# Ordering the first group's attention writes on the scalar engine after the cross-attention weight-fold stores

A Trainium2 kernel in raw Bass, reviewed for correctness before it was run.

## The reference

~~~python
import math
import jax, jax.numpy as jnp
from jax import lax
import numpy as np
D_MODEL = 1024
BATCH = 1
SEQ = 1024
DEPTH = 1
MEM_LEN = 256
MLA_HEADS = 8
QK_NOPE_DIM = 64
QK_ROPE_DIM = 32
V_HEAD_DIM = 64
Q_LORA_RANK = 384
KV_LORA_RANK = 256
MLA_OUT = MLA_HEADS * V_HEAD_DIM
CONV_GROUPS = 8
CONV_DIM = 512
CONV_WIDTH = 3
GROUP_DIM = 64
MIX_WIDTH = MLA_OUT + CONV_DIM
IN_PROJ_COLS = Q_LORA_RANK + KV_LORA_RANK + QK_ROPE_DIM + 3 * CONV_DIM
ROPE_THETA = 10000.0
Q_BLOCK = 128
X_HEADS = 4
X_HEAD_DIM = D_MODEL // X_HEADS
PEER_HEADS = 8
PEER_KEYS = 128
PEER_EXPERTS = PEER_KEYS * PEER_KEYS
PEER_QDIM = 128
PEER_TOPK = 16
PEER_BLOCK = 128
EPS = 1e-6
kernel_name = 'hybrid_mla_shortconv_memxattn_peer'
def rmsnorm(t, g):
    tf = t.astype(jnp.float32)
    tf = tf * lax.rsqrt(jnp.mean(tf * tf, axis=-1, keepdims=True) + EPS)
    return (tf * g.astype(jnp.float32)).astype(t.dtype)
def rope_tables(positions, dim, dtype):
    inv = ROPE_THETA ** (-jnp.arange(0, dim, 2, dtype=jnp.float32) / dim)
    ang = positions.astype(jnp.float32)[..., None] * inv
    return jnp.cos(ang).astype(dtype), jnp.sin(ang).astype(dtype)
def apply_rope(t, cos, sin):
    half = t.shape[-1] // 2
    t1, t2 = t[..., :half], t[..., half:]
    return jnp.concatenate([t1 * cos - t2 * sin, t2 * cos + t1 * sin], axis=-1)
def mla_branch(c_q, c_kv, k_rope_raw, cos, sin, g_q, w_uq, g_kv, w_ukv):
    B, S, _ = c_q.shape
    q = (rmsnorm(c_q, g_q) @ w_uq).reshape(B, S, MLA_HEADS, QK_NOPE_DIM + QK_ROPE_DIM)
    q_nope = q[..., :QK_NOPE_DIM]
    q_rope = apply_rope(q[..., QK_NOPE_DIM:], cos[:, :, None, :], sin[:, :, None, :])
    kv = (rmsnorm(c_kv, g_kv) @ w_ukv).reshape(B, S, MLA_HEADS, QK_NOPE_DIM + V_HEAD_DIM)
    k_nope = kv[..., :QK_NOPE_DIM]
    v = kv[..., QK_NOPE_DIM:]
    k_rope = apply_rope(k_rope_raw, cos, sin)
    scale = 1.0 / math.sqrt(QK_NOPE_DIM + QK_ROPE_DIM)
    kpos = jnp.arange(S)
    def block(i):
        start = i * Q_BLOCK
        qn = lax.dynamic_slice_in_dim(q_nope, start, Q_BLOCK, axis=1)
        qr = lax.dynamic_slice_in_dim(q_rope, start, Q_BLOCK, axis=1)
        s = (jnp.einsum('bqhd,bkhd->bhqk', qn, k_nope)
             + jnp.einsum('bqhd,bkd->bhqk', qr, k_rope)).astype(jnp.float32) * scale
        qpos = start + jnp.arange(Q_BLOCK)
        mask = kpos[None, :] <= qpos[:, None]
        s = jnp.where(mask[None, None], s, -jnp.inf)
        p = jax.nn.softmax(s, axis=-1).astype(v.dtype)
        return jnp.einsum('bhqk,bkhd->bqhd', p, v)
    o = lax.map(block, jnp.arange(S // Q_BLOCK))
    return jnp.transpose(o, (1, 0, 2, 3, 4)).reshape(B, S, MLA_OUT)
def short_conv_branch(gate_b, gate_c, hx, conv_w):
    z = gate_c * hx
    zc = lax.conv_general_dilated(
        z, conv_w[:, None, :].astype(z.dtype), window_strides=(1,),
        padding=[(CONV_WIDTH - 1, 0)], dimension_numbers=('NWC', 'WIO', 'NWC'),
        feature_group_count=CONV_DIM)
    return gate_b * zc
def mixer_block(xn, cos, sin, w_in, g_q, w_uq, g_kv, w_ukv, conv_w, g_out, w_o):
    B, S, _ = xn.shape
    proj = xn @ w_in
    o1 = Q_LORA_RANK
    o2 = o1 + KV_LORA_RANK
    o3 = o2 + QK_ROPE_DIM
    o4 = o3 + CONV_DIM
    o5 = o4 + CONV_DIM
    y_mla = mla_branch(proj[..., :o1], proj[..., o1:o2], proj[..., o2:o3],
                       cos, sin, g_q, w_uq, g_kv, w_ukv)
    y_conv = short_conv_branch(proj[..., o3:o4], proj[..., o4:o5], proj[..., o5:], conv_w)
    y = jnp.concatenate([y_mla, y_conv], axis=-1).reshape(B, S, MIX_WIDTH // GROUP_DIM, GROUP_DIM)
    y = rmsnorm(y, g_out.reshape(MIX_WIDTH // GROUP_DIM, GROUP_DIM)).reshape(B, S, MIX_WIDTH)
    return y @ w_o
def memory_xattn(hn, memn, w_xq, w_xkv, w_xo):
    B, S, D = hn.shape
    M = memn.shape[1]
    q = (hn @ w_xq).reshape(B, S, X_HEADS, X_HEAD_DIM)
    kv = (memn @ w_xkv).reshape(B, M, 2, X_HEADS, X_HEAD_DIM)
    k, v = kv[:, :, 0], kv[:, :, 1]
    s = jnp.einsum('bshd,bmhd->bhsm', q, k).astype(jnp.float32) / math.sqrt(X_HEAD_DIM)
    p = jax.nn.softmax(s, axis=-1).astype(v.dtype)
    o = jnp.einsum('bhsm,bmhd->bshd', p, v).reshape(B, S, D)
    return o @ w_xo
def peer_ffn(hn, w_pq, sub_keys, u_experts, v_experts):
    B, S, D = hn.shape
    T = B * S
    xt = hn.reshape(T, D)
    q = (xt @ w_pq).reshape(T, PEER_HEADS, 2, PEER_QDIM // 2)
    s = jnp.einsum('thcd,hcnd->thcn', q, sub_keys).astype(jnp.float32)
    s_top, i_top = lax.top_k(s, PEER_TOPK)
    cand_s = (s_top[:, :, 0, :, None] + s_top[:, :, 1, None, :]).reshape(T, PEER_HEADS, PEER_TOPK * PEER_TOPK)
    cand_i = (i_top[:, :, 0, :, None] * PEER_KEYS + i_top[:, :, 1, None, :]).reshape(T, PEER_HEADS, PEER_TOPK * PEER_TOPK)
    best_s, best_pos = lax.top_k(cand_s, PEER_TOPK)
    experts = jnp.take_along_axis(cand_i, best_pos, axis=-1)
    gates = jax.nn.softmax(best_s, axis=-1).astype(hn.dtype)
    nb = T // PEER_BLOCK
    def block(args):
        xb, eb, gb = args
        u_sel = jnp.take(u_experts, eb, axis=0)
        a = jax.nn.gelu(jnp.einsum('td,thkd->thk', xb, u_sel)) * gb
        v_sel = jnp.take(v_experts, eb, axis=0)
        return jnp.einsum('thk,thkd->td', a, v_sel)
    out = lax.map(block, (xt.reshape(nb, PEER_BLOCK, D),
                          experts.reshape(nb, PEER_BLOCK, PEER_HEADS, PEER_TOPK),
                          gates.reshape(nb, PEER_BLOCK, PEER_HEADS, PEER_TOPK)))
    return out.reshape(B, S, D)
def setup_inputs(seed: int = 0) -> dict:
    key = jax.random.key(seed)
    ks = iter(jax.random.split(key, 32))
    f32 = jnp.float32
    def nrm(shape, scale):
        return jax.random.normal(next(ks), shape, f32) * scale
    def gain(shape):
        return 1.0 + 0.02 * jax.random.normal(next(ks), shape, f32)
    L = DEPTH
    x = jax.random.normal(next(ks), (BATCH, SEQ, D_MODEL), f32)
    mem = jax.random.normal(next(ks), (BATCH, MEM_LEN, D_MODEL), f32)
    offs = jax.random.randint(next(ks), (BATCH, 1), 0, 1024, dtype=jnp.int32)
    positions = offs + jnp.arange(SEQ, dtype=jnp.int32)[None, :]
    return {
        'x': x,
        'mem': mem,
        'positions': positions,
        'g_mix': gain((L, D_MODEL)),
        'w_in': nrm((L, D_MODEL, IN_PROJ_COLS), D_MODEL ** -0.5),
        'g_q': gain((L, Q_LORA_RANK)),
        'w_uq': nrm((L, Q_LORA_RANK, MLA_HEADS * (QK_NOPE_DIM + QK_ROPE_DIM)), Q_LORA_RANK ** -0.5),
        'g_kv': gain((L, KV_LORA_RANK)),
        'w_ukv': nrm((L, KV_LORA_RANK, MLA_HEADS * (QK_NOPE_DIM + V_HEAD_DIM)), KV_LORA_RANK ** -0.5),
        'conv_w': nrm((L, CONV_WIDTH, CONV_DIM), CONV_WIDTH ** -0.5),
        'g_out': gain((L, MIX_WIDTH)),
        'w_o': nrm((L, MIX_WIDTH, D_MODEL), MIX_WIDTH ** -0.5),
        'g_x': gain((L, D_MODEL)),
        'g_mem': gain((L, D_MODEL)),
        'w_xq': nrm((L, D_MODEL, D_MODEL), D_MODEL ** -0.5),
        'w_xkv': nrm((L, D_MODEL, 2 * D_MODEL), D_MODEL ** -0.5),
        'w_xo': nrm((L, D_MODEL, D_MODEL), D_MODEL ** -0.5),
        'g_ffn': gain((L, D_MODEL)),
        'w_pq': nrm((L, D_MODEL, PEER_HEADS * PEER_QDIM), D_MODEL ** -0.5),
        'sub_keys': nrm((L, PEER_HEADS, 2, PEER_KEYS, PEER_QDIM // 2), (PEER_QDIM // 2) ** -0.5),
        'u_experts': nrm((L, PEER_EXPERTS, D_MODEL), D_MODEL ** -0.5),
        'v_experts': nrm((L, PEER_EXPERTS, D_MODEL), PEER_HEADS ** -0.5),
        'g_final': gain((D_MODEL,)),
    }
def reference(x, mem, positions, g_mix, w_in, g_q, w_uq, g_kv, w_ukv, conv_w, g_out, w_o,
              g_x, g_mem, w_xq, w_xkv, w_xo, g_ffn, w_pq, sub_keys, u_experts, v_experts, g_final):
    cos, sin = rope_tables(positions, QK_ROPE_DIM, x.dtype)
    h = x
    for l in range(DEPTH):
        h = h + mixer_block(rmsnorm(h, g_mix[l]), cos, sin, w_in[l], g_q[l], w_uq[l],
                            g_kv[l], w_ukv[l], conv_w[l], g_out[l], w_o[l])
        h = h + memory_xattn(rmsnorm(h, g_x[l]), rmsnorm(mem, g_mem[l]),
                             w_xq[l], w_xkv[l], w_xo[l])
        h = h + peer_ffn(rmsnorm(h, g_ffn[l]), w_pq[l], sub_keys[l], u_experts[l], v_experts[l])
    return rmsnorm(h, g_final)
_drawn_inputs = setup_inputs
def setup_inputs(seed=0):
    import zlib
    import numpy as np
    out = dict(_drawn_inputs(seed))
    spreads = {}
    factors = {'g_q': 3.173, 'g_out': 2.716, 'g_x': 8.0, 'g_mem': 8.0, 'g_ffn': 22.886, 'g_final': 7.96}
    for name, (base, spread) in spreads.items():
        noise = np.random.default_rng([zlib.crc32(name.encode()), seed]).standard_normal(out[name].shape)
        drawn = base * np.exp(spread * noise) if base else spread * noise
        out[name] = __import__('jax').numpy.asarray(drawn.astype(out[name].dtype))
    for name, factor in factors.items():
        out[name] = (out[name] * factor).astype(out[name].dtype)
    return out
~~~

## The kernel before

This version failed with a data race:

~~~text
RaceCondition: Single-core race (core 0)
WRITE(kT_84) without proper synchronization with prior op READ(fold0_86) that updates fold_stored0 to 64, but this WRITE only waited on fold_stored0 >= 48. The prior op is SDMA packets on HWDGE queue of Activation (qActDynamicHW) engines 0,1,2,3,4,5,6,7,8,9,10,11,12,13,14,15 (#6 on engine 0).
Prior Instruction I-5332 : ACT DMACopy wait:S[dve_out]>=22 out=[dt.float32@cross_b_set+262144:[[2048, 128], [1, 2048]]] in=[dt.float32@fold0_86_set:[[2048, 128], [1, 2048]]] queue=qActDynamicHW mode=Copy oob_is_err=True cce_op=AluOpType.bypass single_packet=False ant_dge_precooked=True  update:S[fold_stored0]+=16
Current Instruction I-5402 : ACT TensorCopy wait:S[bank_set]>=72 out=[dt.float32@kT_84_set:[[8192, 96], [1024, 4], [1, 128]]] in=[dt.float32@ps_set+2560:[[4096, 96], [1, 512]]]  update:S[act_out]++1
~~~

Parts that the change does not touch are left out, as marked.

~~~python
import math
from contextlib import ExitStack
import concourse.bass as bass
from concourse import mybir
F32 = mybir.dt.float32
BF16 = mybir.dt.bfloat16
U32 = mybir.dt.uint32
I32 = mybir.dt.int32
ALU = mybir.AluOpType
ACT = mybir.ActivationFunctionType
AX_X = mybir.AxisListType.X
P = 128
SEQ = 1024
D = 1024
KT = D // P
BLOCKS = SEQ // P
MEM = 256
HEADS = 8
NOPE, ROPE, VDIM = 64, 32, 64
HALF = ROPE // 2
QK = NOPE + ROPE
QRANK, KVRANK = 384, 256
QT, KVT = QRANK // P, KVRANK // P
LT = QT + KVT
CONV = 512
TAPS = 3
GROUPS, GDIM = 16, 64
XHEADS, XDIM = 4, 256
PHEADS, PKEYS, PDIM = 8, 128, 64
TOPK = 16
EXPERTS = PHEADS * TOPK
EPS = 1e-6
NEG = -1e30
LOWEST = -3e38
ROUNDER = 1.5 * 2 ** 23
TURN_PARTS = (6.28125, 0.0019350051879882812, 2 * math.pi - 6.28125 - 0.0019350051879882812)
PI_BELOW = 3.1415925
HALFC = 512
HB = 2
NG = BLOCKS // HB
GT = HB * P
HH = HB * HEADS
WRING = 3
WCHUNK = 2048
RING = 6
RECTS = [(0, 1, 16), (1, 1, 8), (2, 2, 5), (4, 4, 3), (8, 8, 1)]
CAND = sum(ni * nj for _, ni, nj in RECTS)
PB = 3
PASSES = 2
DENSE = PB * PASSES
GTOK = 4
SUB = 16
SUBS = PB * P // SUB
BATCHES = P // GTOK
G_JOBS = BATCHES + 1
JA = 3
GROUP = 8
GROUPS_N = PKEYS // GROUP
VRING = 6
URING = 7
RRING = 9
CHUNK = 2
LOAD_AT = 64
ROOM = {"xT": 1, "c": 3, "gc": 5, "hx": 5, "gb": 3, "qk": 6, "head": 2, "wo": 4, "ca": 4, "cb": 4, "pq": 5, "ps": 1}
TOPK_PIECE = 4
FOURTH_AT, FIFTH_AT = 44, 86
POOL_CONSTS = 25
LATENTS = [(0, 2), (2, 1), (3, 2)]
G_MIX, G_Q, G_KV, G_OUT, G_X, G_MEM = 0, KT, KT + QT, KT + QT + KVT, 2 * KT + QT + KVT, 3 * KT + QT + KVT
G_COLS = 4 * KT + QT + KVT
# ... lines 71 to 81 left out
C_CQ, C_CKVR, C_CONV, C_UQ, C_UKV, C_O, C_A, C_B, C_PQ, C_KEYS = 0, 2, 4, 10, 12, 13, 17, 21, 25, 29
CHUNKS = 30
FOLDS = [("kv", 0), ("kv", 1), ("a", 0), ("a", 1), ("kv", 2), ("kv", 3), ("b", 0), ("b", 1)]
FOLD_CHUNKS = 2 * len(FOLDS)
# ... lines 86 to 119 left out
JOBS = bank_jobs()
JOB = {(part, stage, i): n for n, (part, stage, i, _) in enumerate(JOBS)}
EMPTIER = [who for *_, who in JOBS]
COUNT = [EMPTIER[:n + 1].count(who) for n, who in enumerate(EMPTIER)]
# ... lines 124 to 137 left out
CHUNK_LAST = chunk_last_jobs()
KB = 1024
FIRST_BYTE = 16512
LAST_BYTE = 229344
def layer_kernel(nc, w, out):
    ctx = ExitStack()
    with ctx:
# ... lines 145 to 148 left out
        def sem(name):
            return ctx.enter_context(nc.semaphore(name))
        def dram(name, shape):
            return nc.dram_tensor(name, shape, F32, kind="Internal").ap()
# ... lines 153 to 209 left out
        T = at("T", 88.75, [P, KT, GT])
# ... lines 211 to 265 left out
        ps = ctx.enter_context(nc.psum_tensor("ps", [P, 8, HALFC], F32))
# ... lines 267 to 282 left out
        scaled_set = sem("scaled_set")
        fold_stored = [sem(f"fold_stored{s}") for s in range(2)]
        sq_set = sem("sq_set")
        latr_set = sem("latr_set")
# ... lines 287 to 365 left out
        def _(sp):
# ... lines 367 to 370 left out
            def loads(g, first, last):
                for c, (src, k, cols) in list(enumerate(block_chunks(w)))[first:last]:
                    if g == 0 and c == C_A:
                        for s in range(2):
                            sp.wait_ge(fold_stored[s], 16 * 2)
                    if g == 0 and c == C_B:
                        for s in range(2):
                            sp.wait_ge(fold_stored[s], 16 * 4)
                    load_chunk(chunk_no(g, c), src[k], cols)
            def load_x(g):
# ... lines 381 to 405 left out
                sp.dma_start(gts[:, no % 2].rearrange("p (s t) i -> p s (t i)", s=SUBS),
                             gd[p, :, :, n, :].rearrange("s j x -> j s x")).then_inc(gt_in[no % 2], 16)
            def dense(p):
                for e in range(VRING):
                    load_second(p, e)
                for s in range(2):
                    sp.wait_ge(gs_stored[s], 16 * (SUBS // 2) * (p + 1))
                load_weights(p, 0)
                load_weights(p, 1)
                for e in range(VRING, PKEYS):
                    load_second(p, e)
                    if e % GROUP == VRING - 1 and 1 < e // GROUP + 1 < GROUPS_N:
                        load_weights(p, e // GROUP + 1)
            for name, dst in (("gcol", gcol[:]), ("pos", posi[:])):
                sp.dma_start(dst, w[name]).then_inc(consts_in, 16)
            sp.dma_start(invf[:], w["inv_freq"].to_broadcast([P, HALF])).then_inc(consts_in, 16)
            sp.dma_start(memx[:], w["mem"].rearrange("(m p) d -> p m d", p=P)).then_inc(mem_in, 16)
            load_x(0)
            folds = {"kv": w["w_xkv"], "a": w["w_xqT"], "b": w["w_xo"]}
            for n, (kind, part) in enumerate(FOLDS):
                for q in range(2):
                    load_chunk(2 * n + q, folds[kind][2 * part + q], WCHUNK)
                if n == 1:
                    for k in range(TAPS):
                        sp.dma_start(convw[:, k, :], w["conv_w"][0, k * CONV:(k + 1) * CONV].rearrange("(m p) -> p m", p=P),
                                     allow_slow_non_contiguous=True).then_inc(taps_in, 16)
            for g in range(NG):
                front(g)
            for s in range(HB):
                sp.wait_ge(scores_out[s], 16 * NG)
            sp.wait_ge(h_parked, 16 * NG)
            sp.wait_ge(hn_parked, 16 * NG)
            sp.dma_start(g_fin[:], w["g_final"].to_broadcast([P, D])).then_inc(fin_in, 16)
            sp.dma_start(acc_s[:], h_park[0:PB].rearrange("b p d -> p b d")).then_inc(hs_in, 16)
            for p in range(PASSES):
                dense(p)
            sp.wait_ge(s_stored, 16 * PASSES)
            sp.wait_ge(r_stored, 16 * (BLOCKS - DENSE))
        @block.gpsimd
        def _(pool):
            done = [0]
            def made(ins):
                done[0] += 1
                ins.then_inc(pool_set, 1)
                pool.wait_ge(pool_set, done[0])
            made(pool.memset(ident[:], 0.0))
            made(pool.affine_select(out=ident[:], in_=ident[:], compare_op=ALU.not_equal, fill=1.0, base=0,
                                    pattern=[[-1, P]], channel_multiplier=1))
            made(pool.memset(bones[:], 0.0))
            made(pool.memset(mask[:], 0.0))
            made(pool.memset(ones[:], 1.0))
            made(pool.memset(zt[:], 0.0))
            for a, n, v in ((0, 1, 0.0), (1, 1, 16.0), (2, 1, 8.0), (3, 2, 5.0), (5, 4, 3.0), (9, 7, 1.0)):
                made(pool.memset(start_steps[:, a:a + n], v))
            made(pool.iota(ints[:], pattern=[[1, TOPK]], base=0, channel_multiplier=0))
            made(pool.tensor_copy(ranks[:], ints[:]))
            for k in range(2):
                made(pool.memset(bones[k * GDIM:(k + 1) * GDIM, k * GDIM:(k + 1) * GDIM], 1.0))
            made(pool.affine_select(out=mask[:], in_=mask[:], compare_op=ALU.is_ge, fill=NEG, base=0,
                                    pattern=[[-1, P]], channel_multiplier=1))
            for a, n, step, base in ((0, 3, 0, 0), (1, 1, 0, 16), (2, 2, 5, 24), (4, 4, 3, 34), (8, 8, 1, 46)):
                made(pool.iota(ints[:, a:a + n], pattern=[[step, n]], base=base, channel_multiplier=0))
            made(pool.tensor_copy(starts[:], ints[:]))
            wide = psc[:, 8, :].bitcast(U32)
            made(pool.iota(wide, pattern=[[1, PKEYS]], base=0, channel_multiplier=0))
            made(pool.tensor_copy(iota[:], wide))
            assert done[0] == POOL_CONSTS, done[0]
            def load_block(b):
                g = b // HB
                if b:
                    pool.wait_ge(idx_set, b)
                pool.wait_ge(scores_out[b % HB], 16 * (g + 1))
                pool.dma_start(psc[:].rearrange("p s n -> p (s n)"), pscores[b]).then_inc(psc_in, 16)
                if b >= 2:
                    pool.wait_ge(dot_set, (b - 1) * EXPERTS)
                pool.wait_ge(hn_parked, 16 * (g + 1))
                pool.dma_start(hnb[:, b % 2, :], hn_park[b]).then_inc(hn_in[b % 2], 16)
            load_block(0)
            for b in range(BLOCKS):
                pool.wait_ge(idx_set, b + 1)
                for k in range(EXPERTS):
                    if k == LOAD_AT and b + 1 < BLOCKS:
                        load_block(b + 1)
                    n = b * EXPERTS + k
                    where = bass.IndirectOffsetOnAxis(ap=idx[:, b, k:k + 1], axis=0)
                    if b < DENSE:
                        if n >= URING:
                            pool.wait_ge(dot_set, n - URING + 1)
                        pool.indirect_dma_start(out=urows[:, n % URING, :], out_offset=None, in_=half_rows[:, :],
                                                in_offset=where).then_inc(u_in[n % URING], 16)
                        continue
                    m = n - DENSE * EXPERTS
                    if m == 0:
                        for s in range(HB):
                            pool.wait_ge(scores_out[s], 16 * NG)
                    if m == 3:
                        pool.wait_ge(dot_set, DENSE * EXPERTS)
                    if m == 6:
                        for s in range(2):
                            pool.wait_ge(gs_stored[s], 16 * (SUBS // 2) * PASSES)
                    if m >= RRING:
                        pool.wait_ge(ax_set, m - RRING + 1)
                    pool.indirect_dma_start(out=rows[m % RRING][:], out_offset=None, in_=w["experts"][:, :],
                                            in_offset=where).then_inc(rows_in[m % RRING], 16)
        @block.scalar
        def _(act):
            def root(dst, src, width, times=1.0, bias=0):
                return act.activation(dst, src, ACT.Sqrt, bias=eps[:, bias:bias + 1], scale=times / width)
            def folds():
                for n, (kind, part) in enumerate(FOLDS):
                    if kind == "kv":
                        dst = (xkT, xvT)[part // 2]
                        k0 = 4 * (part % 2)
                        filled(act, "m", kind, 2 * part)
                        act.copy(dst[:, k0:k0 + 2, :], bank("m", kind, 2 * part).rearrange("p (k m) -> p k m", k=2))\
                            .then_inc(act_out, 1)
                        continue
                    for q in range(2):
                        stage = 2 * (part if kind == "a" else 2 + part) + q
                        c = 2 * part + q if kind == "a" else 2 * q + part
                        if stage >= 2:
                            act.wait_ge(fold_stored[q], 16 * (stage // 2))
                        for k in (0, 2):
                            i = 8 * part + 4 * q + k
                            filled(act, "m", kind, i)
                            gain = gcol[:, G_X + 4 * q + k:G_X + 4 * q + k + 1] if kind == "a" else 1.0
                            act.activation(fold[q][:, k, :], bank("m", kind, i), ACT.Copy, scale=gain).then_inc(act_out, 1)
                        emptied(act, "m", kind, 8 * part + 4 * q + 2)
                        emptied(act, "m", kind, 8 * part + 4 * q + 3)
                        act.dma_start(w["cross_" + kind][c], fold[q][:].rearrange("p k m -> p (k m)"))\
                            .then_inc(fold_stored[q], 16)
            def weights_out(b):
                p, first = b // PB, b * G_JOBS
                act.wait_ge(gate_in, b + 1)
                act.activation(gate[:, b, :], gate[:, b, :], ACT.Exp)
                act.wait_ge(dot_set, (b + 1) * EXPERTS)
                act.activation(dots[:, b % 4, :], dots[:, b % 4, :], ACT.Gelu_apprx_tanh).then_inc(val_in, 1)
                act.wait_ge(g_set, first + 1)
                act.copy(selT[:, b % 2].rearrange("p s t -> p (s t)"), ps[:, 6 + first % 2, 0:3 * P]).then_inc(g_out, 1)
                act.drain()
                yield
                def one_hots(k):
                    m = b * BATCHES + k
                    if m >= JA:
                        pm = m - JA
                        act.wait_ge(g_set, pm // BATCHES * G_JOBS + pm % BATCHES + 2)
                    for t in range(GTOK):
                        tok = k * GTOK + t
                        act.activation(onehot[:, m % JA, 0, t, :], iota[:], ACT.Abs, bias=selT[:, b % 2, 1, tok:tok + 1])
                    act.drain()
                    act.activation(onehot[:, m % JA, 0].rearrange("p t j -> p (t j)"),
                                   onehot[:, m % JA, 0].rearrange("p t j -> p (t j)"), ACT.Relu, bias=ones[:, 0:1],
                                   scale=-1.0).then_inc(j_set, 1)
                def evict(k):
                    n = first + 1 + k
                    sub = b % PB * (P // SUB) + k // (SUB // GTOK)
                    slot = sub % 2
                    t0 = k % (SUB // GTOK) * GTOK
                    if t0 == 0 and p * SUBS + sub >= 2:
                        act.wait_ge(gs_stored[slot], 16 * ((p * SUBS + sub) // 2))
                    act.wait_ge(g_set, n + 1)
                    act.copy(gates_s[:, slot, :, t0:t0 + GTOK, :].rearrange("p n t i -> p t n i"),
                             ps[:, 6 + n % 2, :].rearrange("p (t n i) -> p t n i", t=GTOK, n=GROUPS_N)).then_inc(g_out, 1)
                    if t0 + GTOK == SUB:
                        act.wait_ge(g_out, n + 1)
                        act.dma_start(gd[p, sub], gates_s[:, slot].rearrange("p n t i -> p n (t i)")).then_inc(gs_stored[slot], 16)
                for k in range(BATCHES):
                    one_hots(k)
                    if k:
                        evict(k - 1)
                    yield
                evict(BATCHES - 1)
            def front(g, work):
                act.wait_ge(x_in, 16 * (g + 1))
                for b in range(HB):
                    act.drain()
                    act.activation(junk[:], h[:, b, :], ACT.Square, accum_out=ss[:, b:b + 1])
                act.drain()
                root(std[:, 0:HB], ss[:, 0:HB], D).then_inc(root_set, 1)
                for i, (first, n) in enumerate(LATENTS):
                    filled(act, g, "c", i)
                    two = bank(g, "c", i)[:, 0:n * GT].rearrange("p (m t) -> p m t", m=n)
                    act.activation(sq[:, first:first + n, :], two, ACT.Square).then_inc(sq_set, 1)
                    for m in range(n):
                        ins = act.activation(lat[:, first + m, :], two[:, m, :], ACT.Copy,
                                             scale=gcol[:, G_Q + first + m:G_Q + first + m + 1])
                    ins.then_inc(act_out, 1)
                filled(act, g, "kr", 0)
                act.copy(krs[:].rearrange("p b r -> p (b r)"), bank(g, "kr", 0)[:, 0:HB * ROPE]).then_inc(act_out, 1)
                for i in range(2):
                    filled(act, g, "gc", i)
                    act.copy(gcb[:, 2 * i:2 * i + 2, :].rearrange("p m t -> p (m t)"), bank(g, "gc", i)).then_inc(act_out, 1)
                filled(act, g, "ss", 0)
                both = bank(g, "ss", 0)
                root(std[:, 4:4 + HB], both[:, 0:HB], QRANK, QK, 1)
                root(std[:, 4 + HB:4 + 2 * HB], both[:, HB:2 * HB], KVRANK).then_inc(act_out, 1)
                for i in range(2):
                    emptied(act, g, "gb", i)
                    act.activation(gsq[:, 2 * i:2 * i + 2, :], T2[:, 4 + 2 * i:6 + 2 * i, :], ACT.Square).then_inc(gsq_set, 1)
                act.wait_ge(latr_set, g + 1)
                for b in range(HB + 1):
                    if b < HB:
                        tile = qk[b % 2]
                        for s in range(2):
                            filled(act, g, "q", 2 * b + s)
                            act.activation(tile[:, 4 * s:4 * s + 4, :],
                                           bank(g, "q", 2 * b + s)[:, 0:QRANK].rearrange("p (h d) -> p h d", h=4),
                                           ACT.Copy, scale=rinv[:, 4 + b:5 + b]).then_inc(act_out, 1)
                        for s in range(2):
                            filled(act, g, "kv", 2 * b + s)
                            kv = bank(g, "kv", 2 * b + s).rearrange("p (h d) -> p h d", h=4)
                            act.activation(tile[:, HEADS + 4 * s:HEADS + 4 * s + 4, 0:NOPE], kv[:, :, 0:NOPE], ACT.Copy,
                                           scale=rinv[:, 4 + HB + b:5 + HB + b])
                            act.activation(vals[:, g * HB + b, s * 4 * VDIM:(s + 1) * 4 * VDIM]
                                           .rearrange("p (h d) -> p h d", h=4), kv[:, :, NOPE:], ACT.Copy,
                                           scale=rinv[:, 4 + HB + b:5 + HB + b]).then_inc(act_out, 1)
                        filled(act, g, "gss", b)
                        root(gsq[:, 2 * b:2 * b + 2, :].rearrange("p m t -> p (m t)"), bank(g, "gss", b), GDIM).then_inc(act_out, 1)
                    if b:
                        for s in range(2):
                            i = 2 * (b - 1) + s
                            filled(act, g, "qT", i)
                            act.copy(qT[:, 4 * s:4 * s + 4, tokens(b - 1)],
                                     bank(g, "qT", i)[0:QK, :].rearrange("p (h t) -> p h t", h=4)).then_inc(act_out, 1)
                        for s in range(2):
                            i = 2 * (b - 1) + s
                            filled(act, g, "kT", i)
                            first = (g * HB + b - 1) * P
                            act.copy(kT[:, 4 * s:4 * s + 4, first:first + P],
                                     bank(g, "kT", i)[0:QK, :].rearrange("p (h t) -> p h t", h=4)).then_inc(act_out, 1)
                def exps(i):
                    n = key_blocks(g, i) * P
                    act.wait_ge(max_set, g * HH + i + 1)
                    act.activation(probs[:, i % 3, 0:n], head_scores(i, n), ACT.Exp, bias=nmx[:, i % 4:i % 4 + 1],
                                   accum_out=rsum[:, i // HEADS, i % HEADS:i % HEADS + 1]).then_inc(prob_set, 1)
                def turned(i):
                    n = key_blocks(g, i) * P
                    m = min(n, HALFC)
                    act.wait_ge(turn0_set, g * HH + i + 1)
                    if i >= 2:
                        act.wait_ge(weigh_set, g * HH + i - 1)
                    act.copy(probT[:, i % 2, 0:m], ps[:, 4 if g >= NG // 2 else 4 + i % 2, 0:m]).then_inc(pt0_set, 1)
                    if n > HALFC:
                        act.wait_ge(turn1_set, (g - NG // 2) * HH + i + 1)
                        act.copy(probT[:, i % 2, HALFC:n], ps[:, 5, 0:n - HALFC]).then_inc(pt1_set, 1)
                def heads_out(b):
                    act.wait_ge(weigh_set, g * HH + 8 * b + 8)
                    act.copy(ot[:, b, :], ps[:, 6 + b % 2, :])
                    act.activation(osq[:, b, :], ps[:, 6 + b % 2, :], ACT.Square).then_inc(o_out, 1)
                for i in range(HH + 4):
                    if i < HH:
                        exps(i)
                    if 2 <= i < HH + 2:
                        turned(i - 2)
                    if i >= 11 and (i - 11) % 8 == 0:
                        heads_out((i - 11) // 8)
                act.wait_ge(oss_set, g + 1)
                act.activation(orin[:], ostd[:], ACT.Sqrt, scale=1.0 / VDIM).then_inc(root_set, 1)
                for i in range(2 * HB):
                    if i >= HB:
                        emptied(act, g, "wo", i)
                        act.drain()
                        act.activation(junk[:], h[:, i - HB, :], ACT.Square, accum_out=ss[:, 4 + i - HB:5 + i - HB])
                    take(work, 2)
                act.drain()
                root(std[:, 12:12 + HB], ss[:, 4:4 + HB], D, XDIM, 2).then_inc(root_set, 1)
                for i in range(2 * HB):
                    filled(act, g, "hT", i)
                    act.copy(T[:, 4 * (i % 2):4 * (i % 2) + 4, tokens(i // 2)],
                             bank(g, "hT", i).rearrange("p (k t) -> p k t", k=4)).then_inc(act_out, 1)
                    take(work, 2)
                for i in range(2 * HB):
                    half, b = i // HB, i % HB
                    act.wait_ge(xmax_set, g * 2 * HB + i + 1)
                    for hh in range(2):
                        hd = 2 * half + hh
                        ins = act.activation(xprobs[:, b, hd * MEM:(hd + 1) * MEM],
                                             bank(g, "ca", i)[:, hh * MEM:(hh + 1) * MEM], ACT.Exp,
                                             bias=xbias[:, b, hd:hd + 1], scale=rinv[:, 12 + b:13 + b],
                                             accum_out=xsum[:, b, hd:hd + 1])
                    ins.then_inc(act_out, 1)
                    take(work, 2)
                for i in range(2 * HB):
                    filled(act, g, "pT", i)
                    act.copy(T2[:, 4 * (i % 2):4 * (i % 2) + 4, tokens(i // 2)],
                             bank(g, "pT", i).rearrange("p (k t) -> p k t", k=4)).then_inc(act_out, 1)
                    take(work, 2)
                for i in range(2 * HB):
                    if i >= HB:
                        emptied(act, g, "cb", i)
                        act.drain()
                        act.activation(junk[:], h[:, i - HB, :], ACT.Square, accum_out=ss[:, 8 + i - HB:9 + i - HB])
                    take(work, 2)
                act.drain()
                root(std[:, 16:16 + HB], ss[:, 8:8 + HB], D).then_inc(root_set, 1)
                for i in range(2 * HB):
                    filled(act, g, "nT", i)
                    act.copy(T[:, 4 * (i % 2):4 * (i % 2) + 4, tokens(i // 2)],
                             bank(g, "nT", i).rearrange("p (k t) -> p k t", k=4)).then_inc(act_out, 1)
                    take(work, 2)
                for i in range(4):
                    filled(act, g, "pq", i)
                    act.copy(T2[:, 2 * i:2 * i + 2, :].rearrange("p m t -> p (m t)"), bank(g, "pq", i)).then_inc(act_out, 1)
                    take(work, 2)
                act.wait_ge(hn_parked, 16 * (g + 1))
                for i in range(4 * HB):
                    b, j = i // 4, i % 4
                    filled(act, g, "ps", i)
                    first = (j % 2 * PHEADS + j // 2 * 4) * PKEYS
                    act.copy(scores_s[:, b, first:first + HALFC], bank(g, "ps", i)).then_inc(act_out, 1)
                    take(work, 2)
                rest_of(work)
            def first_two():
                yield from weights_out(0)
                yield from weights_out(1)
            def final_roots(p):
                act.wait_ge(sums_out, p + 1)
                for b in range(PB):
                    act.drain()
                    act.activation(junk[:], acc_s[:, b, :], ACT.Square, accum_out=fss[:, b:b + 1])
                act.drain()
                root(fstd[:, 0:PB], fss[:, 0:PB], D).then_inc(froot_set, 1)
            def store_pass(p):
                act.wait_ge(out_set, p * PB + PB)
                act.dma_start(out[p * PB * P:(p + 1) * PB * P, :].rearrange("(b p) d -> p b d", p=P), acc_s[:]).then_inc(s_stored, 16)
            act.wait_ge(dve_set, 1)
            act.wait_ge(angle_set, 1)
            act.activation(sin_t[:], ang[:, 2], ACT.Sin)
            act.activation(cos_t[:], ang[:, 3], ACT.Sin).then_inc(sincos_set, 1)
            act.wait_ge(mem_in, 16)
            for m in range(2):
                act.drain()
                act.activation(junk[:], memx[:, m, :], ACT.Square, accum_out=ss[:, 12 + m:13 + m])
            act.drain()
            root(std[:, 20:22], ss[:, 12:14], D).then_inc(root_set, 1)
            folds()
            for g in range(NG):
                front(g, first_two() if g + 1 == NG else None)
            for b in range(2, DENSE - 1):
                rest_of(weights_out(b))
            final_roots(0)
            rest_of(weights_out(DENSE - 1))
            store_pass(0)
            act.wait_ge(s_stored, 16)
            act.dma_start(acc_s[:], h_park[PB:2 * PB].rearrange("b p d -> p b d")).then_inc(hs_in, 16)
            for b in range(DENSE, BLOCKS):
                r = b - DENSE
                act.wait_ge(dot_set, DENSE * EXPERTS)
                if r:
                    act.wait_ge(r_stored, 16 * r)
                act.dma_start(acc_r[:], h_park[b]).then_inc(hr_in, 16)
                act.wait_ge(gate_in, b + 1)
                act.activation(gate[:, b, :], gate[:, b, :], ACT.Exp).then_inc(rgate_in, 1)
                for c in range(EXPERTS // CHUNK):
                    cols = slice(c * CHUNK, (c + 1) * CHUNK)
                    act.wait_ge(dot_set, b * EXPERTS + (c + 1) * CHUNK)
                    act.activation(dots[:, b % 4, cols], dots[:, b % 4, cols], ACT.Gelu_apprx_tanh).then_inc(ge_set, 1)
                if b + 1 == BLOCKS:
                    final_roots(1)
                    store_pass(1)
                act.wait_ge(ax_set, (r + 1) * EXPERTS)
                act.activation(junk[:], acc_r[:], ACT.Square, accum_out=fss[:, 4 + r:5 + r])
                act.drain()
                root(fstd[:, 4 + r:5 + r], fss[:, 4 + r:5 + r], D).then_inc(froot_set, 1)
                act.wait_ge(out_set, b + 1 if b + 1 == BLOCKS else PB + 1)
                act.dma_start(out[b * P:(b + 1) * P, :], acc_r[:]).then_inc(r_stored, 16)
        @block.tensor
        def _(pe):
            def open_bank(part, stage, i):
                n = JOB[part, stage, i]
                if n >= RING:
                    pe.wait_ge(act_out if EMPTIER[n - RING] == "A" else dve_out, COUNT[n - RING])
                return ps[:, n % RING, :]
            def turn(part, stage, i, src, tiles=4, rows=P):
                dst = open_bank(part, stage, i)
                for k in range(tiles):
                    tr = pe.transpose(dst[0:rows, k * P:(k + 1) * P], src(k), ident[:])
                tr.then_inc(bank_set, 1)
            def project(g, stage, i, c, src, b):
                dst = open_bank(g, stage, i)
                for q in range(2):
                    chunk_in(pe, chunk_no(g, c + q))
                    for k in range(4):
                        mm = pe.matmul(dst, src[:, 4 * q + k, tokens(b)],
                                       chunk(chunk_no(g, c + q))[:, k * HALFC:(k + 1) * HALFC],
                                       start=(q == 0 and k == 0), stop=(q == 1 and k == 3))
                mm.then_inc(bank_set, 1)
            def features(g, stage, i, cols):
                dst = open_bank(g, stage, i)
                for m, (c, col, width) in enumerate(cols):
                    for q in range(2):
                        chunk_in(pe, chunk_no(g, c + q))
                        for k in range(4):
                            mm = pe.matmul(dst[:, m * GT:(m + 1) * GT],
                                           chunk(chunk_no(g, c + q))[:, k * width + col:k * width + col + P],
                                           T[:, 4 * q + k, :], start=(q == 0 and k == 0), stop=(q == 1 and k == 3))
                mm.then_inc(bank_set, 1)
            def folds():
                for n, (kind, part) in enumerate(FOLDS):
                    for q in range(2):
                        chunk_in(pe, 2 * n + q)
# ... lines 807 to 1056 left out
        def _(dve):
# ... lines 1058 to 1192 left out
            def folds():
                for n, (kind, part) in enumerate(FOLDS):
# ... lines 1195 to 1201 left out
                    for q in range(2):
                        stage = 2 * (part if kind == "a" else 2 + part) + q
                        if stage >= 2:
                            dve.wait_ge(fold_stored[q], 16 * (stage // 2))
                        for k in (1, 3):
                            i = 8 * part + 4 * q + k
# ... lines 1208 to 1495 left out
def kernel(**inputs):
# ... lines 1497 to 1526 left out
    w = {k: nc.dram_tensor("in_" + k, a.shape, mybir.dt.from_np(a.dtype), kind="ExternalInput").ap() for k, a in arrays.items()}
    for name in ("cross_a", "cross_b"):
        w[name] = nc.dram_tensor(name, [4, P, WCHUNK], F32, kind="Internal").ap()
    out = nc.dram_tensor("out", [1, SEQ, D], F32, kind="ExternalOutput").ap()
# ... lines 1531 to 1533 left out
~~~

## The change

The kernel folds the memory's keys and values into the cross-attention weights, stages the products in two SBUF buffers `fold[0]` and `fold[1]`, and stores them to the DRAM tensors `cross_a` and `cross_b`. The staging space is used again by the self-attention key tile `kT` once the folds are over. The change makes the scalar engine wait, in the first group only, until all four stores from each staging buffer have finished. It does so before the engine copies any query, key or value of that group.

~~~diff
--- before.py
+++ after.py
@@ -602,8 +602,11 @@
                 for i in range(2):
                     emptied(act, g, "gb", i)
                     act.activation(gsq[:, 2 * i:2 * i + 2, :], T2[:, 4 + 2 * i:6 + 2 * i, :], ACT.Square).then_inc(gsq_set, 1)
                 act.wait_ge(latr_set, g + 1)
+                if g == 0:
+                    for s in range(2):
+                        act.wait_ge(fold_stored[s], 16 * 4)
                 for b in range(HB + 1):
                     if b < HB:
                         tile = qk[b % 2]
                         for s in range(2):
~~~

## The check

The check is the build for the chip, then a run in the instruction-level simulator with its race detector on. The run must end, and the outputs must be finite and agree with the reference within bounds. The ways it can end:

A. it passes
B. a data race: two accesses to the same memory (SBUF, PSUM or DRAM) that nothing orders, a PSUM bank conflict among them
C. a semaphore race: a wait that different increments can meet, or an increment or clear that is not ordered with a wait and can change what the wait sees
D. deadlock or hang: instructions wait on each other for ever, whether the build finds the cycle, the simulator stops, or the run times out
E. NaN or inf turns up in an output or on the way
F. wrong values: finite, but they differ from the reference by more than the check allows
G. a read of memory that was never written or still holds another tile's data, or an access out of bounds
H. the build refuses the kernel: no space, an operand or instruction that the hardware rules do not allow, or a check of the builder such as low-precision accumulation
I. the chip stops the program with an error

## The review, before the run

**The reported hazard.** The last `fold[0]` store raises `fold_stored0` from 48 to 64 while it reads the buffer. ACT's strongest earlier wait is `act.wait_ge(fold_stored[q], 16 * (stage // 2))`, and the largest stage for q=0 is 6, which gives 48. ACT issues the DMA and runs on into `front(0)`, where it writes `kT` over bytes still being read. Issuing the DMA from ACT's own queue does not order its completion before ACT's next write.

**Count.** `FOLDS` has two "a" and two "b" entries, and each runs q = 0 and 1. Stages 0, 2, 4, 6 go to q=0 and stages 1, 3, 5, 7 to q=1. That is four stores of 16 on each semaphore, so 64 is exactly the final value.

**Is 64 unambiguous?** The Trainium skill's page "DMA: Bandwidth & Descriptors" warns that two DMAs in flight on one semaphore can fill each other's count. Here ACT refills `fold[q]`, and so issues the next store, only after the previous store's full count. At most one store per semaphore is in flight. No clear of these semaphores is visible, and they rise no further.

**Placement.** The wait comes after `act.wait_ge(latr_set, g + 1)` and before every ACT write to `qk`, `vals`, `qT` and `kT`. ACT is in order, so `kT` writes of later groups are covered as well. Guarding with `g == 0` is enough because the folds run once.

**The other staging buffer.** The failing write spans four heads of 1024 fp32, 16 KB per partition. The two staging tiles are 8 KB each, so `fold1` may lie under the same write. The loop waits on both semaphores, so either layout is covered.

**Other engines over the same bytes.** DVE also fills the staging tiles (k = 1, 3), behind its own `fold_stored` wait. ACT issues each store only after `emptied(...)` for k = 2, its own, and k = 3, DVE's, and DVE's count for k = 3 includes its k = 1, so those writes precede the DMA. PE reads of `kT` should follow ACT's `act_out`. `exps`, `turned` and `heads_out` run on ACT after the new wait. Score parking and Pool's `psc` load (`scores_out`) come later in the same chain. DVE or SP writes earlier in `front(0)` ran before the reported write without being flagged.

**Deadlock.** All eight stores are issued inside ACT's `folds()`, before `front(0)`. Their prerequisites are already met at issue, and a DMA in progress waits for no compute engine. PE may stall on its six-bank ring while ACT waits, but no store needs PE any more. The stall ends when the DMA ends.

**DRAM.** SP waits for 32 on both semaphores before loading `C_A`, and for 64 before `C_B`. Stages 0 to 3 write `cross_a` and stages 4 to 7 write `cross_b`, so both loads are ordered. Later groups inherit this from SP's program order.

**Layout and numerics.** For "a", `c = 2 * part + q` with gain column `4 * q + k` gives column half `part` and contraction tiles `4 * q + k`. For "b", `c = 2 * q + part` makes `q` the output half. Both agree with how `project` walks two chunks of four tiles. The change alters no value, shape or allocation, and adds no PSUM access.

**Least trust.** The address map is not shown. A DVE, Pool or SP write to space shared with a staging tile, with `xkT`/`xvT` or with the memory tiles could still surface after the point where the earlier run stopped. Through the bank counts ACT has seen PE finish the folds, so its own reuse looks safe. The rest of the kernel past the first `kT` write, with these folded weights, has no result to lean on.

A 0.70, B 0.16, C 0.02, D 0.03, E 0.01, F 0.05, G 0.01, H 0.01, I 0.01

Forecast: A.

## The result

The version failed with a data race.

~~~text
RaceCondition: Single-core race (core 0)
READ(acc_s_101) without proper synchronization with prior op WRITE(acc_s_101) which is DVE instruction #4812, but this READ is only synchronized with DVE instructions through #4811. The current op is SDMA packets on HWDGE queue of Activation (qActDynamicHW) engines 0,1,2,3,4,5,6,7,8,9,10,11,12,13,14,15 (#61 on engine 0).
Prior Instruction I-22005 : DVE TensorScalarPtr out=[dt.float32@acc_s_101_set+2048:[[3072, 128], [1, 1024]]] in=[dt.float32@acc_s_101_set+2048:[[3072, 128], [1, 1024]], dt.float32@frin_80_set+2:[[8, 128], [1, 1]], dt.float32@g_fin_b_120_set:[[1024, 128], [1, 1024]]] op0=AluOpType.mult reverse0=False op1=AluOpType.mult reverse1=False apply_transpose=False is_tensor_scalar_addr=False is_scalar_tensor_tensor=True is_tensor_tensor_scan=False negate_second_output=False  update:S[out_set]++1
Current Instruction I-8550 : ACT DMACopy wait:S[out_set]>=6 out=[dt.float32@out_set+393216:[[1024, 128], [131072, 3], [1, 1024]]] in=[dt.float32@acc_s_101_set:[[3072, 128], [1024, 3], [1, 1024]]] queue=qActDynamicHW mode=Copy oob_is_err=True cce_op=AluOpType.bypass single_packet=False ant_dge_precooked=True  update:S[s_stored]+=16
~~~

## The repair

A later version passed the same check. Against the failing version:

~~~diff
--- before.py
+++ after.py
@@ -723,19 +723,19 @@
                 yield from weights_out(1)
             def final_roots(p):
                 act.wait_ge(sums_out, p + 1)
                 for b in range(PB):
                     act.drain()
                     act.activation(junk[:], acc_s[:, b, :], ACT.Square, accum_out=fss[:, b:b + 1])
                 act.drain()
                 root(fstd[:, 0:PB], fss[:, 0:PB], D).then_inc(froot_set, 1)
             def store_pass(p):
-                act.wait_ge(out_set, p * PB + PB)
+                act.wait_ge(out_set, PB if p == 0 else 2 * PB + 1)
                 act.dma_start(out[p * PB * P:(p + 1) * PB * P, :].rearrange("(b p) d -> p b d", p=P), acc_s[:]).then_inc(s_stored, 16)
             act.wait_ge(dve_set, 1)
             act.wait_ge(angle_set, 1)
             act.activation(sin_t[:], ang[:, 2], ACT.Sin)
             act.activation(cos_t[:], ang[:, 3], ACT.Sin).then_inc(sincos_set, 1)
             act.wait_ge(mem_in, 16)
             for m in range(2):
                 act.drain()
                 act.activation(junk[:], memx[:, m, :], ACT.Square, accum_out=ss[:, 12 + m:13 + m])
~~~

## Why

The fault is in `store_pass`: `act.wait_ge(out_set, p * PB + PB)`. With `PB = 3`, pass 0 waits for 3 and pass 1 for 6. That count is right only if nothing but the dense passes raises `out_set` before pass 1 ends.

The ACT code shows that something else does. For `b` from `DENSE` (6) to 7, the block's own store waits `act.wait_ge(out_set, b + 1 if b + 1 == BLOCKS else PB + 1)`. Block 6 therefore waits for 4 and block 7 for 8.

ACT is in order. In the trip for block 6 it takes that block's root, waits for 4 and issues the store. Only in the trip for block 7 does it run `final_roots(1)` and `store_pass(1)`. The multiply in the message takes its per-partition scale from `frin`, which should derive from the roots in `fstd`. Pass 1 can therefore not be scaled before `final_roots(1)`.

The fourth increment, which ACT has to see first, must come from block 6. The order is three for pass 0, one for block 6, three for pass 1 and one for block 7. Pass 1 thus supplies numbers 5, 6 and 7, and a wait for 6 can return with only two of its three blocks scaled.

The message fits this number by number. The store goes to `out_set+393216`, which is 3 × 128 × 1024, the first row of pass 1. It reads all three 1024-wide blocks of `acc_s`. The unordered write is at `acc_s_101_set+2048`, the third block, and raises `out_set`. The wait covers DVE through #4811 and the write is #4812, one increment short.

The repair changes only the wait, to `PB if p == 0 else 2 * PB + 1`. Pass 0 keeps 3. Pass 1 waits for 7, which includes the third multiply. The eighth increment cannot stand in for it, because block 7's root is taken after `store_pass(1)` in ACT's code. This is a real cure: the DMA is now issued after the last write to what it reads. The version with it passed.

The change under review has no part in this fault. The `store_pass` line was already in the version before, whose run stopped earlier at `kT`. With the `fold_stored` waits the `kT` race was no longer reported and the run reached this later point. The repair keeps those waits, and the version with both passed the check.

The DVE code that raises `out_set` is left out, so its order is inferred from ACT's waits, the message and the repair. Whether the stored values would in fact have been wrong in the failing run is not shown.

## On a chip

It could do harm on a chip: the store can be issued before the third block's multiply in place has finished, so output rows of that block may go out without the final norm's scale. This rests on the code and on the Trainium skill's page "DMA: Bandwidth & Descriptors", which puts the first byte of such a DMA at about 0.6 µs and says that any semaphore wait happens on the issuing sequencer before dispatch, so nothing later holds the DMA back. How often the read would overtake the multiply is not run.

## The review in hindsight

The review argued that the new wait is sound, and the later runs agree. It did not follow up its own remark, which was right: "The rest of the kernel past the first `kT` write, with these folded weights, has no result to lean on." It saw that the earlier run vouched for nothing after that point, yet it counted increments only for `fold_stored` and gave A 0.70. Its 0.16 for B was argued from shared addresses, not from a short count.

The ACT code pointed to the fault before any run. `store_pass` waits for `p * PB + PB`, which is 6 for pass 1. The store of block 6, issued earlier on the same engine, waits for `PB + 1`, which is 4. Listing the increments as 3, 1, 3, 1 puts the last block of pass 1 at 7. The final wait of 8 agrees with that list, and 6 does not. The DVE lines, which are left out, were not needed to see this mismatch, only to confirm the order.

## What to carry to other kernels

When a run stops at its first race, it says nothing about the code after that point; a fix for that race calls for recounting the later semaphores too. Where several stages raise one semaphore, write the increments in the order that the program enforces and check every wait against that list; if the increments are equal, such as the +1s here, and nothing enforces an order, a count below the total does not say which of them have run. A formula such as `p * PB + PB` fails once another stage's increment falls between two passes. Two waits on the same semaphore that imply different orders are a sign to look for.
